# A change to a kernel

A Trainium2 kernel in raw Bass. Each change is traced through the code before it is run; then its result is given, and at the end why.

## The inputs

From the reference program:

~~~python
D_MODEL = 1024
BATCH = 1
SEQ = 1024
DEPTH = 2
CHUNK = 64
N_A_LAYERS = DEPTH // 2
N_B_LAYERS = DEPTH - N_A_LAYERS
HG_HEADS = 8
HG_EXPAND = 128
HG_F_DIM = HG_HEADS * HG_EXPAND
HG_V_DIM = D_MODEL
HG_HEAD_V = HG_V_DIM // HG_HEADS
HG_IN_DIM = 2 * HG_F_DIM + 2 * HG_V_DIM
SW_Q_HEADS = 16
SW_KV_HEADS = 4
SW_HEAD_DIM = D_MODEL // SW_Q_HEADS
SW_GROUP = SW_Q_HEADS // SW_KV_HEADS
SW_KV_DIM = SW_KV_HEADS * SW_HEAD_DIM
WINDOW = 128
WINDOW_CHUNKS = WINDOW // CHUNK
D_FF = 4 * D_MODEL
EPS = 1e-6
kernel_name = "hgrn2_yoco_swa_sink_hybrid"
_drawn_inputs = setup_inputs
def setup_inputs(seed: int = 0) -> dict:
    key = jax.random.key(seed)
    ks = jax.random.split(key, 24)
    n = lambda k, shape, s: jax.random.normal(k, shape, jnp.float32) * s
    D = D_MODEL
    return {
        "x": n(ks[0], (BATCH, SEQ, D), 1.0),
        "c": n(ks[1], (BATCH, D), 1.0),
        "ada_w": n(ks[2], (DEPTH, D, 6 * D), 0.5 * D ** -0.5),
        "ada_b": n(ks[3], (DEPTH, 6 * D), 0.02),
        "norm_mix": 1.0 + n(ks[4], (DEPTH, D), 0.02),
        "norm_mlp": 1.0 + n(ks[5], (DEPTH, D), 0.02),
        "mlp_w1": n(ks[6], (DEPTH, D, D_FF), D ** -0.5),
        "mlp_w2": n(ks[7], (DEPTH, D_FF, D), D_FF ** -0.5),
        "hg_w_in": n(ks[8], (N_A_LAYERS, D, HG_IN_DIM), D ** -0.5),
        "hg_w_out": n(ks[9], (N_A_LAYERS, HG_V_DIM, D), HG_V_DIM ** -0.5),
        "hg_g_norm": 1.0 + n(ks[10], (N_A_LAYERS, HG_HEAD_V), 0.02),
        "hg_lb_gamma": n(ks[11], (N_A_LAYERS, HG_F_DIM), 1.0),
        "kv_ada_w": n(ks[12], (D, 2 * D), 0.5 * D ** -0.5),
        "kv_ada_b": n(ks[13], (2 * D,), 0.02),
        "kv_norm": 1.0 + n(ks[14], (D,), 0.02),
        "kv_w": n(ks[15], (D, 2 * SW_KV_DIM), D ** -0.5),
        "kv_b": n(ks[16], (2 * SW_KV_DIM,), 0.02),
        "sw_w_q": n(ks[17], (N_B_LAYERS, D, SW_Q_HEADS * SW_HEAD_DIM), D ** -0.5),
        "sw_b_q": n(ks[18], (N_B_LAYERS, SW_Q_HEADS * SW_HEAD_DIM), 0.02),
        "sw_w_o": n(ks[19], (N_B_LAYERS, SW_Q_HEADS * SW_HEAD_DIM, D), (SW_Q_HEADS * SW_HEAD_DIM) ** -0.5),
        "sw_sinks": n(ks[20], (N_B_LAYERS, SW_Q_HEADS), 1.0),
        "final_norm": 1.0 + n(ks[21], (D,), 0.02),
    }
def setup_inputs(seed=0):
    import zlib
    import numpy as np
    out = dict(_drawn_inputs(seed))
    spreads = {}
    factors = {'norm_mix': 8.0,
     'norm_mlp': 4.596,
     'hg_g_norm': 8.0,
     'kv_ada_b': 8.0,
     'kv_norm': 8.0,
     'kv_b': 64.0,
     'sw_b_q': 22.281,
     'sw_sinks': 8.0,
     'final_norm': 7.791}
    for name, (base, spread) in spreads.items():
        noise = np.random.default_rng([zlib.crc32(name.encode()), seed]).standard_normal(out[name].shape)
        drawn = base * np.exp(spread * noise) if base else spread * noise
        out[name] = __import__('jax').numpy.asarray(drawn.astype(out[name].dtype))
    for name, factor in factors.items():
        out[name] = (out[name] * factor).astype(out[name].dtype)
    return out
~~~

## The kernel

This version passes the check below. Parts that the changes do not touch are left out, as marked.

~~~python
import concourse.bass as bass
from concourse import mybir
from contextlib import ExitStack
P = 128
T = 1024
D = 1024
KT = D // P
HALF = 512
NHALF = T // HALF
HEADS = 8
NCH = T // P
LEVELS = 7
# ... lines 13 to 23 left out
ADA_FIRST = 2 * D // ADA_N
PRO_STEPS = ADA_FIRST // 2 * KT
# ... lines 26 to 38 left out
SH1, SC1, G1, SH2, SC2, G2, KSH, KSC, SH1B, SC1B, G1B, SH2B, SC2B, G2B = (8 * i for i in range(14))
# ... lines 40 to 46 left out
        self.n = dict.fromkeys(("unit", "tile", "set0", "set1", "aux", "head", "ada", "red",
                                "rs", "hid", "sqadd", "xn", "h", "norm"), 0)
# ... lines 49 to 53 left out
    def add(self, name, k=1):
        self.n[name] += k
# ... lines 56 to 63 left out
def build(nc, xT, weights, ada, cols, ident_in, masks_in, outT):
# ... lines 65 to 67 left out
    with ctx:
        def sb(name, shape, dt=f32):
            return ctx.enter_context(nc.sbuf_tensor(name, shape, dt))
        def sem(name):
            return ctx.enter_context(nc.semaphore(name))
# ... lines 73 to 81 left out
        ones = sb("ones", [P, P])
# ... lines 83 to 100 left out
        q_b, k_b, f_b, fp_b, vt_b, v_b, a_b, kt_b, s_b, g_b, on_b = (z(i) for i in range(11))
        osq_b = vt_b
        o_hi = over("o_hi", 11, [P, 2, T], f32r)
        o_lo = over("o_lo", 13, [P, 2, T], f32r)
        sq_b = [z(9), z(10)]
        xn_b = sq_b
        sum_b, rb_b, diag_b = z(8), z(13), z(12)
# ... lines 108 to 111 left out
        hid_hi = over("hid_hi", 0, [P, 2, GROUP, T], f32r)
        hid_lo = over("hid_lo", 4, [P, 2, GROUP, T], f32r)
        relu_b = [z(14), z(15)]
        kT = zone[:, 0:2 * T].rearrange("p (t n) -> p t n", t=2)
        v_al = zone[:, 2 * T:4 * T].rearrange("p (j n) -> p j n", n=256)
        v_sh = zone[:, 4 * T:6 * T].rearrange("p (j n) -> p j n", n=256)
# ... lines 118 to 120 left out
        qT = zone[:, 8 * T:16 * T].rearrange("p (a n g q) -> p a n g q", a=2, g=4, q=QCH)
        acc = [ctx.enter_context(nc.psum_tensor(f"acc{s}", [P, T], f32)) for s in range(2)]
        lev = ctx.enter_context(nc.psum_tensor("lev", [P, T], f32))
        aux = ctx.enter_context(nc.psum_tensor("aux", [P, T], f32))
        h_read = sem("h_read")
        vecs_in, const_in = sem("vecs_in"), sem("const_in")
        pro_read = sem("pro_read")
        x_in = [sem(f"x_in{k}") for k in range(KT)]
        const_set = sem("const_set")
        masks_set = sem("masks_set")
        raw_in = [sem(f"raw_in{s}") for s in range(2)]
        hi_split = sem("hi_split")
        lo_split = sem("lo_split")
        acc_ready = sem("acc_ready")
        acc_free = [sem(f"acc_free{s}") for s in range(2)]
        aux_ready, aux_free = sem("aux_ready"), sem("aux_free")
        pro_in = [sem(f"pro_in{s}") for s in range(4)]
        ada_in = [sem(f"ada_in{s}") for s in range(2)]
        ada_step = sem("ada_step")
        mod_done = sem("mod_done")
        c_sig, c_act_done, lb_exp = sem("c_sig"), sem("c_act_done"), sem("lb_exp")
        lb_step = sem("lb_step")
        gain_done = sem("gain_done")
        sq_done, sq_added = sem("sq_done"), sem("sq_added")
        ms_step, ms_ready, rstd_ready = sem("ms_step"), sem("ms_ready"), sem("rstd_ready")
        xn_done, hf_done, hhi_done, h_ready = sem("xn_done"), sem("hf_done"), sem("hhi_done"), sem("h_ready")
        f_raw, gates_done = sem("f_raw"), sem("gates_done")
        q_sig, g_sig = sem("q_sig"), sem("g_sig")
        lev_ready, lev_copied, merged = sem("lev_ready"), sem("lev_copied"), sem("merged")
        state_done, a_zero = sem("state_done"), sem("a_zero")
        osq_done, osq_summed = sem("osq_done"), sem("osq_summed")
        ohi_done, o_split = sem("ohi_done"), sem("o_split")
        sqr_done, hidhi_done, hid_done = (sem(n) for n in ("sqr_done", "hidhi_done", "hid_done"))
        s_ready, p_exp, p_done, t_ready, pt_done, o_ready = (
            sem(n) for n in ("s_ready", "p_exp", "p_done", "t_ready", "pt_done", "o_ready"))
        sm_step, snk_exp, att_done, pmask = sem("sm_step"), sem("snk_exp"), sem("att_done"), sem("pmask")
        fin_done, out_done = sem("fin_done"), sem("out_done")
# ... lines 158 to 163 left out
        def half(c):
            return slice(c * HALF, (c + 1) * HALF)
# ... lines 166 to 169 left out
        for j in range(1, LEVELS + 1):
            FP_AT[2 ** j] = at
            at += T >> j
        def fprod(L):
            return f_b if L == 1 else fp_b[:, FP_AT[L]:FP_AT[L] + T // L]
        MLP_LOOP = (NGROUPS - 2) // 2
        @block.sync
        def _(eng):
            eng.dma_start(vecs[:, :], cols).then_inc(vecs_in, 16)
            for j in range(ADA_FIRST):
                if j == 2:
                    eng.dma_start(ident[:, :], ident_in).then_inc(const_in, 16)
                    eng.dma_start(stage_b, masks_in).then_inc(const_in, 16)
# ... lines 183 to 185 left out
                if j >= 4:
                    if j % 2 == 0:
                        eng.wait_ge(ada_step, KT * ((j - 4) // 2 + 1))
                    else:
                        eng.wait_ge(pro_read, (j - 4) // 2 + 1)
# ... lines 191 to 198 stand in the diff
                    eng.dma_start(raw[:, s, :], weights[i * 2 + s]).then_inc(raw_in[s], 16)
            for c in range(NHALF):
                for k in range(KT):
                    eng.wait_ge(fin_done, c * KT + k + 1)
                    eng.dma_start(outT[k][:, half(c)], out_b[k][:, half(c)]).then_inc(out_done, 16)
            eng.wait_ge(out_done, 16 * KT * NHALF)
        @block.gpsimd
        def _(eng):
            eng.memset(ones[:, :], 1.0).then_inc(const_set, 1)
            eng.memset(mhalf[:, :], -0.5).then_inc(const_set, 1)
            eng.wait_ge(const_in, 32)
            for j in range(LEVELS + 1):
                w = 64 if j < LEVELS else P
                at = j * HALF
# ... lines 213 to 221 stand in the diff
                eng.wait_ge(ms_ready, n("rs", 1))
                eng.tensor_tensor(rstd[:, s, w], ms[:, s, w], mhalf[:, w], ALU.pow)\
# ... lines 224 to 230 stand in the diff
                root()
                root()
                n.leave(3)
            root()
            for _ in range(4):
                for c in range(NHALF):
                    root(c * 4, 4)
        @block.scalar
        def _(eng):
            n = Counts()
            def split_hi(ahead=1):
                s = (n.n["unit"] + ahead) % 2
                eng.wait_ge(raw_in[s], n("unit", 8 * (ahead - s + 2), 8))
                ge(eng, acc_ready, n("tile"))
                eng.activation(w_hi[:, s, :], raw[:, s, :], ACT.Copy).then_inc(hi_split, 1)
            def load_ada():
                s = (n.n["ada"] + 1) % 2
                eng.wait_ge(ada_step, ada_count(n))
                eng.dma_start(ada_raw[:, s, :], ada[n("ada", 2 * ADA_FIRST + 1)]).then_inc(ada_in[s], 16)
            def take(s):
# ... lines 251 to 268 stand in the diff
            def modulate(i, g_row, shift_at, free, c=None):
                k = i % KT
                w = half(c) if c is not None else slice(0, T)
                eng.wait_ge(xn_done, n("xn", i + 1))
                if i == 0:
                    eng.wait_ge(gain_done, 2 * g_row + 2)
                if k >= 2:
                    eng.wait_ge(h_ready, n("h", i - 1))
                eng.activation(hf_b[k % 2][:, w], xn_b[k % 2][:, w], ACT.Identity,
                               bias=modv[:, shift_at + k:shift_at + k + 1],
                               scale=gain[:, g_row, k:k + 1]).then_inc(hf_done, 1)
                eng.wait_ge(hf_done, n("xn", i + 1))
                ge(eng, *free)
                eng.activation(h_hi[:, k, w], hf_b[k % 2][:, w], ACT.Copy).then_inc(hhi_done, 1)
            def normed(steps):
                n.add("xn", steps)
                n.add("h", steps)
            def last_two(load, end):
                split_hi()
                for c in range(NHALF):
                    for d in range(KT):
                        if load and c == 0 and d % 4 == 0:
                            load()
                        n.add(f"set{n.n['tile'] % 2}")
                        n.add("tile")
                        if c == 1 and d == KT - 1 and not end:
                            split_hi(3)
                        square(d, c)
                        if c == 1 and d == 3 and not end:
                            split_hi(2)
                        yield c, d
                    n.add("sqadd", KT)
            def norm(end, rows=None, load=None, columns=False):
                read = None
                for c, d in last_two(load, end):
                    if c == 0 and d == KT - 1:
                        read = n("tile")
                    if c == 1 and d == 4:
# ... lines 307 to 323 stand in the diff
            eng.wait_ge(lb_step, 1)
            eng.activation(small[:, 2, :], small[:, 1, :], ACT.Exp).then_inc(lb_exp, 1)
# ... lines 326 to 339 stand in the diff
                load_ada()
                if tail:
                    n.add("aux")
                    eng.wait_ge(aux_ready, n("aux"))
# ... lines 344 to 346 left out
                if not tail:
                    split_hi(2)
# ... lines 349 to 354 left out
            def acc_now():
                return acc[set_now()][:, :]
            def slot_q(tail):
                if tail:
                    split_hi()
                load_ada()
                if tail:
                    n.add("aux")
                    eng.wait_ge(aux_ready, n("aux"))
# ... lines 364 to 383 left out
            def slot_g():
# ... lines 385 to 387 left out
                eng.wait_ge(aux_ready, n("aux"))
# ... lines 389 to 416 left out
            eng.wait_ge(aux_ready, n("aux"))
# ... lines 418 to 420 left out
            eng.wait_ge(aux_ready, n("aux"))
# ... lines 422 to 448 left out
            def slot_b(ada_too):
                if ada_too:
                    load_ada_or_stop()
                slot_m(4)
            def mlp(ada_too, end, rows=None):
                def first(g):
                    for un in range(GROUP):
                        slot_a(ada_too, un, g)
                def second(g):
                    slot_b(ada_too)
                    if ada_too:
                        n.add("aux")
                    slot_b(ada_too)
                first(0)
                first(1)
                second(0)
                with eng.Fori(0, MLP_LOOP) as i:
                    n.enter(i, MLP_TWO_ADA if ada_too else MLP_TWO)
                    for g in (1, 2):
                        first(g + 1)
                        second(g)
                    n.leave(MLP_LOOP)
# ... lines 471 to 481 stand in the diff
                dst = kT[:, j, :] if j < 2 else vt2_b[j - 2]
                eng.activation(dst, acc_now(), ACT.Identity, bias=col("kvb", j))\
# ... lines 484 to 492 stand in the diff
                v = (v_al, v_sh)[w]
                m = 8 - w
# ... lines 495 to 539 left out
            def o_hi_part(p):
                for k in range(4 * p, 4 * p + 4):
                    eng.wait_ge(att_done, 8 * p + 8)
                    eng.wait_ge(acc_ready, q_tiles)
# ... lines 544 to 563 left out
        def _(eng):
            n = Counts()
            def mm6(out, wh, wl, rh, rl, start, stop):
                for w, r, a, b in ((wh, rh, start, False), (wh, rl, False, False), (wl, rh, False, stop)):
                    for c in range(NHALF):
                        ins = eng.matmul(out[:, c * HALF:(c + 1) * HALF], w,
                                         r[:, c * HALF:(c + 1) * HALF], start=a, stop=b)
                return ins
            def mm3(out, wh, wl, rh, rl, start, stop, c):
                w = half(c)
                eng.matmul(out[:, w], wh, rh[:, w], start=start, stop=False)
                eng.matmul(out[:, w], wh, rl[:, w], start=False, stop=False)
                return eng.matmul(out[:, w], wl, rh[:, w], start=False, stop=stop)
            def unit(parts_hi, parts_lo, tiles=1, ready=None, inject=None, release=False):
                s = n.n["unit"] % 2
                eng.wait_ge(lo_split, n("unit", 1))
                kn = KT // tiles
                for d in range(tiles):
                    st = n.n["tile"] % 2
                    ge(eng, acc_free[st], n(f"set{st}"))
                    for k in range(kn):
                        sub = d * kn + k
                        if inject and sub in inject:
                            inject[sub]()
# ... lines 588 to 590 left out
                        ins = mm6(acc[st], w_hi[:, s, at:at + P], w_lo[:, s, at:at + P],
                                  parts_hi(k), parts_lo(k), k == 0, k == kn - 1)
                        if release and k < kn - 1:
                            ins.then_inc(h_read, 1)
                    ins.then_inc(acc_ready, 1)
                    n.add("tile")
                    n.add(f"set{st}")
# ... lines 598 to 626 stand in the diff
                for c in range(NHALF):
                    for d in range(KT):
                        un = d // 4
                        if c == 0 and d % 4 == 0:
                            eng.wait_ge(lo_split, n("unit", un + 1))
                        if c == 1 and d == 0 and columns:
                            columns()
                        if c == 1 and d == 2:
                            square_sums(0)
                        if c == 1 and d == 5:
                            spread(0)
                        st = n.n["tile"] % 2
                        ge(eng, acc_free[st], n(f"set{st}"))
                        su = (s + un) % 2
                        for k in range(2):
                            if ready and c == 0 and d == 0:
                                ready(k)
                            at = (k * 4 + d % 4) * P
                            ins = mm3(acc[st], w_hi[:, su, at:at + P], w_lo[:, su, at:at + P],
                                      parts_hi(k), parts_lo(k), k == 0, k == 1, c)
                        ins.then_inc(acc_ready, 1)
                        n.add("tile")
                        n.add(f"set{st}")
                n.add("unit", 2)
            def h_hi_k(k):
                return h_hi[:, k, :]
            def h_lo_k(k):
                return h_lo[:, k, :]
            def aux_take():
                ge(eng, aux_free, n("aux"))
                n.add("aux")
            def square_sums(c):
                eng.wait_ge(sq_added, n("sqadd", KT))
                n.add("sqadd", KT)
                aux_take()
                for j in range(NCH // 2):
                    at = c * HALF + j
                    ins = eng.matmul(aux[:, at:at + 1], sum_b[:, c * HALF + j * P:c * HALF + (j + 1) * P],
                                     ones[:, 0:1], start=True, stop=True)
                ins.then_inc(aux_ready, 1)
            def spread(c):
# ... lines 668 to 674 stand in the diff
                for j in range(4):
                    ins = eng.matmul(aux[:, at + j:at + j + 1], ada_acc[:, s, j * P:(j + 1) * P],
                                     ones[:, 0:1], start=True, stop=True)
# ... lines 678 to 681 left out
            aux_take()
            for j in range(ADA_FIRST):
                if j % 2 == 0:
                    eng.wait_ge(ada_step, KT * (j // 2 + 1))
                    for at in (2 * j, 2 * j + 1):
                        ins = eng.matmul(aux[:, at:at + 1], pro_acc[:, at * P:(at + 1) * P],
                                         ones[:, 0:1], start=True, stop=True)
                else:
                    eng.wait_ge(pro_in[j % 4], 16 * (j // 4 + 1))
                    for m in range(2):
                        at = 2 * j + m
                        for k in range(KT):
                            w = k * ADA_N + m * P
# ... lines 695 to 711 stand in the diff
                    eng.wait_ge(acc_free[1], n("set1"))
                    eng.wait_ge(gates_done, n("head", 2, 2))
                    ge(eng, lev_copied, n("head", 0, 8))
                    for c in range(NCH):
                        ins = eng.matmul(lev[:, c * P:(c + 1) * P], k_b[:, c * P:(c + 1) * P],
                                         q_b[:, c * P:(c + 1) * P], start=True, stop=True)
                else:
# ... lines 719 to 722 left out
                    for c in range(NCH):
                        right = halves(q_b[:, c * P:(c + 1) * P], L)[:, :, 1, :]
                        at = bank * HALF + c * 64
# ... lines 726 to 728 left out
            def turn_8(src, m=NCH, first=0):
                aux_take()
                for c in range(m):
                    ins = eng.transpose(aux[:, c * P:(c + 1) * P],
                                        src[:, first + c * P:first + (c + 1) * P], ident[:, :])
                ins.then_inc(aux_ready, 1)
            def turn_v():
                eng.wait_ge(acc_free[0], n("set0"))
# ... lines 737 to 740 left out
            def updates():
                aux_take()
                for c in range(NCH - 1):
                    eng.matmul(aux[:, c * P:(c + 1) * P], kt_b[:, c * P:(c + 1) * P],
                               v_b[:, c * P:(c + 1) * P], start=True, stop=True)
                ada_sums(T - 4).then_inc(aux_ready, 1)
            def head_out():
                eng.wait_ge(lev_copied, n("head", 0, 8))
                aux_take()
                for c in range(NCH):
                    ins = eng.matmul(aux[:, c * P:(c + 1) * P], a_b[:, c * P:(c + 1) * P],
# ... lines 752 to 755 left out
                ins.then_inc(aux_ready, 1)
            def turn_o():
                turn_8(on_b)
            def out_pair(first_wait):
                def ready(d, k):
                    if d == 0 and k == 0:
                        eng.wait_ge(o_split, first_wait)
                for _ in range(2):
                    unit(lambda k: o_hi[:, k, :], lambda k: o_lo[:, k, :], 4, ready)
# ... lines 765 to 771 stand in the diff
                    levels = {3: lambda: scores(0), 5: lambda: scores(1), 7: lambda: scores(2)}
                    if not (first and e == 0):
                        levels[1] = turn_o
                    unit(h_hi_k, h_lo_k, 1, None, levels)
                    if e == 0 and not first:
                        out_pair(n("head"))
                    unit(h_hi_k, h_lo_k, 1, None,
# ... lines 779 to 790 left out
            turn_o()
            eng.wait_ge(o_split, HEADS)
            last_two(lambda k: o_hi[:, k, :], lambda k: o_lo[:, k, :])
# ... lines 794 to 800 stand in the diff
                        n.add("hid")
                        if ada_too:
                            n.add("ada")
                def second(par, behind, sums):
                    for un in range(2):
# ... lines 806 to 810 left out
                        if ada_too:
                            n.add("ada")
                def sums():
                    aux_take()
                    ada_sums(0).then_inc(aux_ready, 1)
                s = sums if ada_too else None
                first(0)
                first(1)
                second(0, GROUP, s)
                with eng.Fori(0, MLP_LOOP) as i:
                    n.enter(i, MLP_TWO_ADA if ada_too else MLP_TWO)
                    for g in (1, 2):
                        first(g + 1)
                        second(g % 2, GROUP, s)
                    n.leave(MLP_LOOP)
                par = (NGROUPS - 1) % 2
                last_two(lambda k: hid_hi[:, par, k, :], lambda k: hid_lo[:, par, k, :],
                         lambda k: eng.wait_ge(hid_done, n("hid", k + 1 - GROUP)), s)
# ... lines 829 to 835 stand in the diff
            def turn_values(t, w):
                for st in range(2):
                    eng.wait_ge(acc_free[st], v_sets[st])
                turn_8(vt2_b[t], 8 - w, w * QCH)
            unit(h_hi_k, h_lo_k, 1, lambda d, k: eng.wait_ge(h_ready, n("h", k + 1)))
            n.add("h", KT)
            for t in range(KV_TILES):
                unit(h_hi_k, h_lo_k, 1, None,
                     {2: lambda: turn_values(t, 0), 5: lambda: turn_values(t, 1)})
            unit(h_hi_k, h_lo_k)
            q_sets = [[n.n["set0"] + 2 * p, n.n["set1"] + 2 * p] for p in range(2)]
# ... lines 847 to 915 left out
        def _(eng):
            n = Counts()
            def split_lo(ahead=1):
                s = (n.n["unit"] + ahead) % 2
                eng.wait_ge(hi_split, n("unit", ahead + 1))
                eng.tensor_tensor(w_lo[:, s, :], raw[:, s, :], w_hi[:, s, :].bitcast(f32), ALU.subtract)\
                   .then_inc(lo_split, 1)
            def take(wait=True):
                if wait:
                    eng.wait_ge(acc_ready, n("tile", 1))
# ... lines 926 to 929 left out
            def ada_unit():
# ... lines 931 to 934 left out
                for k in range(ADA_KH):
# ... lines 936 to 940 left out
                    else:
                        eng.wait_ge(ada_step, ada_steps(k))
                        ins = eng.scalar_tensor_tensor(out=dst, in0=src, scalar=cv, in1=dst,
                                                       op0=ALU.mult, op1=ALU.add)
                    ins.then_inc(ada_step, 1)
                n.add("ada")
            def ada_steps(k):
                return n("ada", PRO_STEPS + k, ADA_KH)
# ... lines 949 to 953 left out
            def stream(gate_at, d, c=None):
                s = take()
                w = half(c) if c is not None else slice(0, T)
                eng.scalar_tensor_tensor(out=x[:, d, w], in0=acc[s][:, w],
# ... lines 958 to 967 stand in the diff
                       .then_inc(sq_added, 2)
                else:
                    eng.wait_ge(sq_added, n("sqadd", k))
                    eng.tensor_tensor(sum_b[:, w], sum_b[:, w], sq_b[k % 2][:, w], ALU.add)\
                       .then_inc(sq_added, 1)
            def mean(first=0, width=8, at=0):
                s = n.n["rs"] % 2
                n.add("aux")
                eng.wait_ge(aux_ready, n("aux"))
                eng.tensor_scalar(ms[:, s, first:first + width], aux[:, at:at + width], 1.0 / D, EPS,
                                  ALU.mult, ALU.add).then_inc(ms_ready, 1)
            def diagonal(first=0, width=8):
                s = n.n["rs"] % 2
                eng.wait_ge(rstd_ready, n("rs", 1))
                n.add("rs")
                eng.tensor_tensor(diag_b[:, first * P:(first + width) * P]
                                  .rearrange("p (c t) -> p c t", t=P),
                                  ident[:, :].rearrange("p (o t) -> p o t", o=1)
                                  .broadcast_to([P, width, P]),
                                  rstd[:, s, first:first + width].rearrange("p (c o) -> p c o", o=1)
                                  .broadcast_to([P, width, P]),
                                  ALU.mult).then_inc(aux_free, 1)
                n.add("aux")
            def rb_ready():
                eng.wait_ge(aux_free, n("aux"))
            def normed(steps):
                n.add("h", steps)
                n.add("xn", steps)
            def xn_step(i, c=None):
                k = i % KT
                w = half(c) if c is not None else slice(0, T)
                if k >= 2:
                    eng.wait_ge(hf_done, n("xn", i - 1))
                eng.tensor_tensor(xn_b[k % 2][:, w], x[:, k, w], rb_b[:, w], ALU.mult)\
                   .then_inc(xn_done, 1)
            def lo_step(i, c=None):
                k = i % KT
                w = half(c) if c is not None else slice(0, T)
                eng.wait_ge(hhi_done, n("h", i + 1))
                eng.tensor_tensor(h_lo[:, k, w], hf_b[k % 2][:, w], h_hi[:, k, w].bitcast(f32),
                                  ALU.subtract).then_inc(h_ready, 1)
            def last_two(gate_at, ada_too=False, columns=None, set_gains=None, between=None):
                for d in range(KT):
                    stream(gate_at, d, 0)
                    if d == 0:
                        split_lo()
                    add_square(d - 1, 0)
                    if d % 4 == 1 and ada_too:
                        ada_unit()
                add_square(KT - 1, 0)
                n.add("sqadd", KT)
                for d in range(KT):
                    if d == 5:
# ... lines 1021 to 1026 stand in the diff
                            columns()
                            eng.wait_ge(aux_free, n("aux"))
                        if set_gains:
                            set_gains()
                    if d == 1:
# ... lines 1032 to 1058 stand in the diff
                    xn_step(i, 1)
                    if i > KT:
                        lo_step(i - 1, 1)
                lo_step(2 * KT - 1, 1)
                normed(2 * KT)
# ... lines 1064 to 1085 left out
            for j in range(0, ADA_FIRST, 2):
                eng.wait_ge(pro_in[j % 4], 16 * (j // 4 + 1))
                dst = pro_acc[:, j * ADA_N:(j + 1) * ADA_N]
                for k in range(KT):
                    src = pro_b[j % 4][:, k * ADA_N:(k + 1) * ADA_N]
                    if k == 0:
                        ins = eng.tensor_scalar(dst, src, cact[:, 0:1], None, ALU.mult)
                    else:
                        eng.wait_ge(ada_step, j // 2 * KT + k)
# ... lines 1095 to 1126 stand in the diff
                    eng.tensor_tensor(q_b, q_b, f_b, ALU.mult).then_inc(merged, 1)
                    return
                L = 2 ** (j - 2)
# ... lines 1130 to 1134 left out
                nb = T // (2 * L)
# ... lines 1136 to 1139 left out
            def keep(j):
                if j == 0:
                    eng.copy_predicated(a_b, masks[:, LEVELS * HALF:], lev[:, :]).then_inc(lev_copied, 1)
# ... lines 1143 to 1145 left out
                eng.copy_predicated(
                    halves(a_b, L)[:, :, 1, :],
                    masks[:, (j - 1) * HALF:j * HALF].rearrange("p (b l) -> p b l", l=L),
                    lev[:, bank * HALF:(bank + 1) * HALF].rearrange("p (b l) -> p b l", l=L))\
                   .then_inc(lev_copied, 1)
            def states():
                n.add("aux")
                eng.wait_ge(aux_ready, n("aux"))
                mod_cols(T - 4).then_inc(mod_done, 1)
# ... lines 1155 to 1180 left out
            def gate_out():
                n.add("aux")
                eng.wait_ge(acc_free[1], n("set1"))
                eng.wait_ge(aux_ready, n("aux"))
# ... lines 1185 to 1221 left out
            def slot_i(tail):
# ... lines 1223 to 1226 left out
                else:
                    eng.wait_ge(a_zero, 1)
                eng.wait_ge(gates_done, n("head", 2, 2))
                eng.wait_ge(acc_free[1], n("set1"))
# ... lines 1231 to 1280 left out
            def mlp(ada_too, gate_at, end):
# ... lines 1282 to 1288 left out
                def first(g):
# ... lines 1290 to 1300 left out
                def second():
                    for un in range(2):
                        for d in range(4):
# ... lines 1304 to 1310 left out
                            if un == 0 and d == 2 and ada_too:
                                group_cols()
                        n.add("unit")
                def group_cols():
                    n.add("aux")
                    eng.wait_ge(aux_ready, n("aux"))
                    mod_cols(0).then_inc(aux_free, 1)
                first(0)
                first(1)
                second()
                with eng.Fori(0, MLP_LOOP) as i:
                    n.enter(i, MLP_TWO_ADA if ada_too else MLP_TWO)
                    for g in (1, 2):
                        first(g + 1)
# ... lines 1325 to 1328 left out
                gains(2, "kvn", KSC)
                gains(3, "mix1", SC1B)
            mlp(True, G2, lambda columns: norm(G2, True, columns, attention_gains))
# ... lines 1332 to 1352 stand in the diff
            def maxima(b):
                eng.wait_ge(s_ready, b + 1)
                if b % 8 == 0:
# ... lines 1356 to 1387 left out
            def heads_out(b):
                p, m = b // 8, b % 8
                eng.wait_ge(o_ready, b + 1)
                eng.tensor_copy(qT[:, p, 2 * m:2 * m + 2, :, :].rearrange("p c g q -> p (c g q)"),
                                aux[:, 0:HALF]).then_inc(att_done, 1)
# ... lines 1393 to 1459 left out
def kernel(**inputs):
# ... lines 1461 to 1507 left out
    def columns(v):
# ... lines 1509 to 1513 left out
    parts = dict(c=columns(a["c"][0]), mix0=columns(a["norm_mix"][0]), mix1=columns(a["norm_mix"][1]),
# ... lines 1515 to 1540 left out
~~~

## The check

Each version is built for the chip and then run in the instruction-level simulator with its race detector on. The run must end, and the outputs must be finite and agree with the reference within bounds. A version can fail by a data race, a semaphore race, a deadlock, NaN or inf, wrong values, a read of memory that it has not written, or a refusal by the build. The simulator fills memory that was never written with NaN and refuses most reads of bytes that still belong to an earlier tile.

## Change 1, to the kernel above

~~~diff
--- before.py
+++ after.py
@@ -191,8 +191,9 @@
                 eng.dma_start(pro_b[j % 4].rearrange("p (h n) -> p h n", h=2),
                               ada[2 * j:2 * j + 2].rearrange("h p n -> p h n"))\
                    .then_inc(pro_in[j % 4], 16)
-            for k in range(KT):
-                eng.dma_start(x[:, k, :], xT[k]).then_inc(x_in[k], 16)
+            for c in range(NHALF):
+                for k in range(KT):
+                    eng.dma_start(x[:, k, half(c)], xT[k][:, half(c)]).then_inc(x_in[k], 16)
             with eng.Fori(1, N_UNITS // 2) as i:
                 for s in range(2):
                     eng.wait_ge(lo_split, i * 2 + (s - 1))
@@ -213,9 +214,6 @@
                 eng.tensor_copy(masks[:, at:at + NCH * w].rearrange("p (c m) -> p c m", c=NCH),
                                 stage_b[:, j * 64:j * 64 + w].rearrange("p (o m) -> p o m", o=1)
                                 .broadcast_to([P, NCH, w])).then_inc(masks_set, 1)
-            eng.wait_ge(ada_step, PRO_STEPS)
-            eng.wait_ge(aux_ready, 1)
-            eng.memset(a_b, 0.0).then_inc(a_zero, 1)
             n = Counts()
             def root(first=0, width=8):
                 s, w = n.n["rs"] % 2, slice(first, first + width)
@@ -224,7 +222,11 @@
                    .then_inc(rstd_ready, 1)
                 n.add("rs")
             eng.wait_ge(const_set, 2)
-            root()
+            for c in range(NHALF):
+                root(c * 4, 4)
+            eng.wait_ge(ada_step, PRO_STEPS)
+            eng.wait_ge(aux_ready, 1)
+            eng.memset(a_b, 0.0).then_inc(a_zero, 1)
             root()
             with eng.Fori(0, 3) as i:
                 n.enter(i, dict(rs=2))
@@ -251,18 +253,18 @@
                 eng.wait_ge(acc_ready, n("tile", 1))
                 n.add("tile")
                 n.add(f"set{s}")
-            def square(k, c=None):
-                w = half(c) if c is not None else slice(0, T)
-                if c is None:
-                    eng.wait_ge(x_in[k], 16)
+            def square(k, c, loaded=False):
+                w = half(c)
+                if loaded:
+                    eng.wait_ge(x_in[k], 16 * (c + 1))
                 else:
                     st = (n.n["tile"] + 1) % 2
                     eng.wait_ge(acc_free[st], n(f"set{st}"))
                 if k >= 2:
                     eng.wait_ge(sq_added, n("sqadd", k - 1))
                 eng.activation(sq_b[k % 2][:, w], x[:, k, w], ACT.Square).then_inc(sq_done, 1)
-            def spread(c=None):
-                w = half(c) if c is not None else slice(0, T)
+            def spread(c):
+                w = half(c)
                 n.add("aux", 2)
                 eng.wait_ge(aux_ready, n("aux"))
                 eng.activation(rb_b[:, w], aux[:, w], ACT.Copy).then_inc(aux_free, 1)
@@ -307,17 +309,20 @@
                         if columns:
                             n.add("aux")
                         spread(0)
-                    if c == 1 and d in (4, 5) and rows:
-                        modulate(d - 4, *rows, (acc_ready, read), 0)
+                        if rows:
+                            modulate(0, *rows, (acc_ready, read), 0)
                 n.add("unit", 2)
                 if end:
                     spread(1)
-                    return
-                for i in range(2, KT):
-                    modulate(i, *rows, (acc_ready, read), 0)
-                spread(1)
+                else:
+                    finish_norm(1, rows, (acc_ready, read), (acc_ready, n("tile")))
+            def finish_norm(first, rows, free_0, free_1):
+                for i in range(first, KT):
+                    modulate(i, *rows, free_0, 0)
+                    if i == KT - 2:
+                        spread(1)
                 for i in range(KT, 2 * KT):
-                    modulate(i, *rows, (acc_ready, n("tile")), 1)
+                    modulate(i, *rows, free_1, 1)
                 normed(2 * KT)
             eng.wait_ge(vecs_in, 16)
             eng.activation(small[:, 0, :], col("c", 0, 8), ACT.Sigmoid).then_inc(c_sig, 1)
@@ -326,14 +331,13 @@
             eng.dma_start(ada_raw[:, 0, :], ada[2 * ADA_FIRST]).then_inc(ada_in[0], 16)
             split_hi(0)
             split_hi(1)
-            for k in range(KT):
-                square(k)
-            n.add("sqadd", KT)
+            for c in range(NHALF):
+                for k in range(KT):
+                    square(k, c, True)
+                n.add("sqadd", KT)
             n.add("aux")
-            spread()
-            for k in range(KT):
-                modulate(k, 0, SH1, (acc_ready, 0))
-            normed(KT)
+            spread(0)
+            finish_norm(0, (0, SH1), (acc_ready, 0), (acc_ready, 0))
             def slot_f(tail):
                 if tail:
                     split_hi()
@@ -471,11 +475,15 @@
                 norm(end, rows, load_ada_or_stop if ada_too else None, ada_too)
             mlp(True, False, (2, KSH))
             for j in range(4):
-                if j > 1:
+                if j == 2:
                     split_hi()
                 if j == 3:
-                    for k in range(5):
-                        modulate(k, 3, SH1B, (h_read, k + 1))
+                    for k in range(KT):
+                        modulate(k, 3, SH1B, (h_read, k + 1) if k < KT - 1 else
+                                 (acc_ready, n("tile", 1)))
+                        if k == 1:
+                            split_hi()
+                    normed(KT)
                 take(n.n["tile"] % 2)
                 if j == 0:
                     split_hi(2)
@@ -484,9 +492,6 @@
                    .then_inc(acc_free[set_now()], 1)
                 n.add("unit")
             split_hi(1)
-            for k in range(5, KT):
-                modulate(k, 3, SH1B, (acc_ready, n("tile")))
-            normed(KT)
             def turn_v(t, w):
                 n.add("aux")
                 eng.wait_ge(aux_ready, n("aux"))
@@ -598,29 +603,26 @@
                 if inject and KT in inject:
                     inject[KT]()
                 n.add("unit")
-            def two_units(in_halves, inject=None):
+            def two_units(inject):
                 s = n.n["unit"] % 2
-                eng.wait_ge(lo_split, n("unit", 2))
                 for st in range(2):
                     ge(eng, acc_free[st], n(f"set{st}"))
                 st = n.n["tile"] % 2
-                parts = NHALF if in_halves else 1
-                for c in range(parts):
+                for c in range(NHALF):
                     for k in range(KT):
-                        if inject and c == 0 and k in inject:
+                        if c == 0 and k in inject:
                             inject[k]()
                         eng.wait_ge(h_ready, n("h", c * KT + k + 1))
                         at = k * P
                         for e in range(2):
+                            if c == 0 and k == 0:
+                                eng.wait_ge(lo_split, n("unit", e + 1))
                             se, te = (s + e) % 2, (st + e) % 2
                             wh, wl = w_hi[:, se, at:at + P], w_lo[:, se, at:at + P]
-                            if in_halves:
-                                ins = mm3(acc[te], wh, wl, h_hi_k(k), h_lo_k(k), k == 0, k == KT - 1, c)
-                            else:
-                                ins = mm6(acc[te], wh, wl, h_hi_k(k), h_lo_k(k), k == 0, k == KT - 1)
-                            if k == KT - 1 and c == parts - 1:
+                            ins = mm3(acc[te], wh, wl, h_hi_k(k), h_lo_k(k), k == 0, k == KT - 1, c)
+                            if k == KT - 1 and c == NHALF - 1:
                                 ins.then_inc(acc_ready, 1)
-                for name, m in (("tile", 2), ("unit", 2), ("set0", 1), ("set1", 1), ("h", parts * KT)):
+                for name, m in (("tile", 2), ("unit", 2), ("set0", 1), ("set1", 1), ("h", NHALF * KT)):
                     n.add(name, m)
             def last_two(parts_hi, parts_lo, ready=None, columns=None):
                 s = n.n["unit"] % 2
@@ -668,7 +670,7 @@
                 aux_take()
                 eng.matmul(aux[:, half(c)], ones[:, :], diag_b[:, half(c)], start=True, stop=True)\
                    .then_inc(aux_ready, 1)
-            second_half = {2: lambda: square_sums(1), 6: lambda: spread(1)}
+            second_half = {3: lambda: square_sums(1), 6: lambda: spread(1)}
             def ada_sums(at):
                 s = n.n["red"] % 2
                 eng.wait_ge(ada_step, n("red", PRO_STEPS + 4 * ADA_KH, 4 * ADA_KH))
@@ -695,17 +697,8 @@
                             ins = eng.matmul(aux[:, at:at + 1], pro_b[j % 4][:, w:w + P],
                                              cact[:, k:k + 1], start=k == 0, stop=k == KT - 1)
                     ins.then_inc(pro_read if j < ADA_FIRST - 1 else aux_ready, 1)
-            aux_take()
-            eng.wait_ge(sq_added, KT)
-            n.add("sqadd", KT)
-            for c in range(NCH):
-                ins = eng.matmul(aux[:, c:c + 1], sum_b[:, c * P:(c + 1) * P], ones[:, 0:1],
-                                 start=True, stop=True)
-            ins.then_inc(aux_ready, 1)
-            aux_take()
-            for c in range(NHALF):
-                ins = eng.matmul(aux[:, half(c)], ones[:, :], diag_b[:, half(c)], start=True, stop=True)
-            ins.then_inc(aux_ready, 1)
+            square_sums(0)
+            spread(0)
             eng.wait_ge(const_in, 32)
             def scores(j):
                 if j == 0:
@@ -765,7 +758,7 @@
             def pair(first):
                 for e in range(2):
                     if first and e == 0:
-                        two_units(False)
+                        two_units(second_half)
                     else:
                         unit(h_hi_k, h_lo_k, 1, None, {2: turn_k, 5: updates})
                         unit(h_hi_k, h_lo_k, 1, None, {2: head_out})
@@ -794,7 +787,7 @@
             def mlp(ada_too):
                 def first(g):
                     if g == 0:
-                        two_units(True, second_half)
+                        two_units(second_half)
                     for _ in range(GROUP):
                         if g:
                             unit(h_hi_k, h_lo_k)
@@ -829,7 +822,7 @@
                 if ada_too:
                     n.add("ada", 2)
             mlp(True)
-            two_units(True, second_half)
+            two_units(second_half)
             unit(h_hi_k, h_lo_k)
             unit(h_hi_k, h_lo_k, release=True)
             v_sets = n.n["set0"], n.n["set1"]
@@ -958,10 +951,10 @@
                                          scalar=modv[:, gate_at + d:gate_at + d + 1], in1=x[:, d, w],
                                          op0=ALU.mult, op1=ALU.add)\
                    .then_inc(acc_free[s], 1)
-            def add_square(k, c=None):
+            def add_square(k, c):
                 if k < 1:
                     return
-                w = half(c) if c is not None else slice(0, T)
+                w = half(c)
                 eng.wait_ge(sq_done, n("sqadd", k + 1))
                 if k == 1:
                     eng.tensor_tensor(sum_b[:, w], sq_b[0][:, w], sq_b[1][:, w], ALU.add)\
@@ -1021,6 +1014,8 @@
                         rb_ready()
                         between(0)
                     stream(gate_at, d, 1)
+                    if d == KT - 1:
+                        between(3)
                     add_square(d - 1, 1)
                     if d == 0:
                         if columns:
@@ -1032,27 +1027,33 @@
                         mean(0, 4)
                     if d == 3:
                         diagonal(0, 4)
-                    if d >= 5:
+                    if d in (5, 6):
                         between(d - 4)
                 add_square(KT - 1, 1)
                 n.add("sqadd", KT)
                 n.add("unit", 2)
             def norm(gate_at, ada_too=False, columns=None, set_gains=None):
                 def step(i):
-                    if i == 3:
+                    if i == 0:
+                        xn_step(0, 0)
+                        split_lo(2)
+                    elif i == 1:
+                        xn_step(1, 0)
+                    elif i == 2:
+                        lo_step(0, 0)
+                    else:
                         split_lo(3)
+                last_two(gate_at, ada_too, columns, set_gains, step)
+                finish_norm(2)
+            def finish_norm(first):
+                for i in range(first, KT):
                     xn_step(i, 0)
                     if i:
                         lo_step(i - 1, 0)
-                    if i == 0:
-                        split_lo(2)
-                last_two(gate_at, ada_too, columns, set_gains, step)
-                step(4)
-                mean(4, 4, HALF)
-                step(5)
-                step(6)
-                diagonal(4, 4)
-                step(7)
+                    if i == 4:
+                        mean(4, 4, HALF)
+                    if i == 6:
+                        diagonal(4, 4)
                 lo_step(KT - 1, 0)
                 rb_ready()
                 for i in range(KT, 2 * KT):
@@ -1095,32 +1096,31 @@
                         ins = eng.scalar_tensor_tensor(out=dst, in0=src, scalar=cact[:, k:k + 1],
                                                        in1=dst, op0=ALU.mult, op1=ALU.add)
                     ins.then_inc(ada_step, 1)
-            for k in range(1, 4):
-                add_square(k)
+                if j in (2, 4):
+                    split_lo(j // 2 - 1)
+            for k in range(1, KT):
+                add_square(k, 0)
+            n.add("sqadd", KT)
+            for k in range(1, 3):
+                add_square(k, 1)
             n.add("aux")
             eng.wait_ge(aux_ready, n("aux"))
             eng.tensor_tensor(modv[:, 0:16], aux[:, 0:16], col("adab", 0, 16), ALU.add)\
                .then_inc(aux_free, 1)
             eng.wait_ge(aux_free, n("aux"))
             gains(0, "mix0", SC1)
-            split_lo(0)
-            add_square(4)
-            add_square(5)
-            split_lo(1)
-            add_square(6)
-            add_square(7)
+            for k in range(3, 5):
+                add_square(k, 1)
+            eng.wait_ge(const_in, 32)
+            mean(0, 4)
+            add_square(5, 1)
+            diagonal(0, 4)
+            for k in range(6, KT):
+                add_square(k, 1)
             n.add("sqadd", KT)
-            eng.wait_ge(const_in, 32)
-            mean()
-            diagonal()
             rb_ready()
             eng.wait_ge(masks_set, LEVELS + 1)
-            for k in range(KT):
-                xn_step(k)
-                if k:
-                    lo_step(k - 1)
-            lo_step(KT - 1)
-            normed(KT)
+            finish_norm(0)
             def merge(j):
                 if j == 1:
                     eng.wait_ge(lev_ready, n("head", 1, 8))
@@ -1332,21 +1332,20 @@
             for j in range(4):
                 if j == 0:
                     split_lo(2)
-                if j > 1:
+                if j == 2:
                     split_lo()
                 if j == 3:
-                    for k in range(5):
+                    for k in range(KT):
                         xn_step(k)
                         if k:
                             lo_step(k - 1)
+                        if k == 2:
+                            split_lo()
+                    lo_step(KT - 1)
+                    normed(KT)
                 take(False)
                 n.add("unit")
             split_lo()
-            for k in range(5, KT):
-                xn_step(k)
-                lo_step(k - 1)
-            lo_step(KT - 1)
-            normed(KT)
             n.add("aux", 4)
             def blocks(buf):
                 return buf.rearrange("p (j n) -> p j n", n=P)
~~~

### Trace

1. The hunks, in order.
- Sync: the load of `x[:, k, :]` becomes two loads per k, `half(0)` for all k and then `half(1)` for all k, each with `.then_inc(x_in[k], 16)`.
- GpSimd: the first `root()` becomes `root(0,4)` and `root(4,4)`, ahead of the `a_b` memset and its two waits.
- ScalarE: `square` takes c and `loaded` and waits `16 * (c + 1)`. `spread` always takes c. `finish_norm` is shared between the prologue and the MLP norm, and the key/value modulates are gathered at j == 3.
- TensorE: `two_units` always works in halves with injections and waits `lo_split` per unit. `square_sums(1)` moves to k = 3. The prologue uses `square_sums(0)` and `spread(0)`.
- VectorE: `add_square` takes c, `between` is rearranged, `finish_norm` is added, `split_lo` moves into the ada loop, and the key/value steps are gathered.

2. Input loads. Question: can `eng.wait_ge(x_in[k], 16 * (c + 1))` pass on the wrong increments? Take k = 0. The sync queue issues DMA A (`x[:, 0, 0:512]`, +16 on `x_in[0]`), then A-loads for k = 1..7, then DMA B (`x[:, 0, 512:1024]`, +16 on the same `x_in[0]`). Between A and B the new lines contain no wait, neither on `x_in` nor on any consumer. Both can therefore be in flight.

3. ScalarE's first square waits `x_in[0] >= 16`. The Trainium skill's DMA page says a DMA's 16 is a count of engines that finish independently, that completion is not FIFO per issuing engine, and that with two DMAs in flight on one semaphore an intermediate multiple of 16 can be reached by a mixture. With, say, 13 from A and 3 from B, the value is 16 while A's last three engines are still writing. The read of `x[:, 0, 0:512]` would then meet bytes that have not landed.

4. Does anything close this? Issue order on the sync queue does not order completion. Seven other loads lie between A and B for one k, but that is distance, not an edge. The second wait, 32, is sound, since both must be complete. The first one is not. Before the change, `x_in[k]` took one increment and one wait value.

5. Comparison with the other DMA semaphores, to see whether the count of 16 is a pattern elsewhere. `const_in` takes two loads and is waited at 32, the total. `pro_in[j % 4]` is reused only after `ada_step` or `pro_read`, which follow its consumer. `raw_in[s]` is reissued after `lo_split`. `out_done` is waited at the full `16 * KT * NHALF`. None waits at a partial total with both loads in flight, so `x_in` stands alone here.

6. aux order in the prologue. TensorE takes: column sums (ready 1), `square_sums(0)` (2), `spread(0)` (3), `square_sums(1)` (4), `spread(1)` (5). ScalarE adds 1 and then 2 in `spread(0)`, waiting for 3, and then 5. VectorE: 1 for modv, `mean` waits 2, `diagonal` brings the count to 3, the second `mean` waits 4. The counts agree.

7. Could the injections deadlock? `square_sums(1)` at k = 3 follows `h_ready` 3, produced by `lo_step(2)` in trip i = 3. VectorE asks for `mean(4, 4, HALF)` after i = 4, so the producer is reachable. `spread(1)` at k = 6 follows `h_ready` 6, from `lo_step(5)` in trip i = 6, just before `diagonal(4, 4)`. ScalarE runs `modulate(6)`, then `spread(1)`, then `modulate(7)`. `xn_step(7)` needs `hf_done` 6, already met. No cycle.

8. GpSimd. `root(0,4)` needs `ms_ready` 1 and `root(4,4)` needs 2, both given by `mean` without needing `a_zero`. The `rs` count rises by 2 in both GpSimd and VectorE where it rose by 1, so the slots still agree. Eight head roots remain: one, three trips of two, one. The memset keeps both waits, and `slot_i` shows `eng.wait_ge(a_zero, 1)`. Which other buffers share z(6) cannot be told in full from the printed lines.

9. `sq_b` and `xn_b` are the same bytes. `xn_step(0, 0)` writes columns 0..511 after all c = 0 adds, which sit earlier on VectorE and were waited through `sq_added` and the `rstd` chain. Squares for c = 1 write columns 512..1023. Half 1 of `xn_step` comes after `rb_ready`, which follows the sums of half 1. No overlap.

10. MLP norm. In the second half VectorE does xn 0 before stream 5, xn 1 after it, `lo_step(0)` after stream 6, `split_lo(3)` after stream 7. ScalarE runs `modulate(0)` after `square(4)`, then squares 5 and 6, then `split_hi(3)` before `square(7)`. `modulate(0)` waits for xn 0, which needs only `spread(0)`, issued earlier on ScalarE. `split_lo(3)` waits a split whose own wait is the tile that stream 7 takes. This runs through.

11. Key/value part. At j == 3 ScalarE does modulates 0 and 1, then `split_hi()`, whose slot belonged to the preceding unit; `ge(eng, acc_ready, n("tile"))` covers that read. `h_hi` row k is overwritten after `(h_read, k + 1)` for k < 7, and row 7 after the next `acc_ready`. VectorE's `split_lo()` after `lo_step(1)` matches. Closed.

12. `two_units` waits `lo_split` for unit 0 and unit 1 just before each one's first matmul; `mm3` uses start at k = 0 for each half, and each half is its own bank of 512 fp32. Sound.

13. Weighing. The only fault found is in `x_in[k]`: the wait at 16 can be met by either of two unordered DMA increments. That is a semaphore race, present in the program's structure for all eight k at the first squares. The stale read of x is its consequence. A race detector that tracks increments should report it as such; one that treated the queue as FIFO would let it through. The forecast is a semaphore race.

Verdict before the run: it fails with a semaphore race (chance of passing: 12 in 100).

### Result

The version failed with a semaphore race.

~~~text
SemaphoreRace: Activation (I-217) waits for semaphore $104 x_in0 >= 16, which can be met by SP (I-73) (incremented it to 16) and also by SP (I-81) (incremented it to 32): on hardware the wait may pass after either.
~~~

## Trying a fix

Step 3 found this fault: Activation I-217 waits for `x_in0 >= 16`, while SP I-73 raises it to 16 and SP I-81, the half-1 load of k = 0, to 32. Each of the 16 loads can be given its own semaphore; that keeps all of them in flight without a wait on SP.

~~~diff
--- before.py
+++ after.py
@@ -126,5 +126,5 @@
         vecs_in, const_in = sem("vecs_in"), sem("const_in")
         pro_read = sem("pro_read")
-        x_in = [sem(f"x_in{k}") for k in range(KT)]
+        x_in = [sem(f"x_in{k}") for k in range(NHALF * KT)]
         const_set = sem("const_set")
         masks_set = sem("masks_set")
@@ -194,5 +194,5 @@
             for c in range(NHALF):
                 for k in range(KT):
-                    eng.dma_start(x[:, k, half(c)], xT[k][:, half(c)]).then_inc(x_in[k], 16)
+                    eng.dma_start(x[:, k, half(c)], xT[k][:, half(c)]).then_inc(x_in[c * KT + k], 16)
             with eng.Fori(1, N_UNITS // 2) as i:
                 for s in range(2):
@@ -257,5 +257,5 @@
                 w = half(c)
                 if loaded:
-                    eng.wait_ge(x_in[k], 16 * (c + 1))
+                    eng.wait_ge(x_in[c * KT + k], 16)
                 else:
                     st = (n.n["tile"] + 1) % 2
~~~

Each entry of `x_in` now receives one increment of 16 and is waited for at 16, so no second load can satisfy a wait. The eight added semaphores take the printed list from number 104 to about 180, under 256 unless left-out lines add many. The prologue's `aux`, `sqadd` and `rs` counts agree on the engines. What remains is a fault in left-out code, such as another use of `x_in` or a buffer sharing bytes with `a_b`. Chance of passing: 87 in 100.

The patched version passed the check.

The run confirms that the version with one semaphore per load passes; the patched version was not run on a chip. The patch cures the fault and gives up nothing but eight more semaphores: no wait is added on SP, and all 16 loads may still be in flight. The printed lines show no other place to mend. That no left-out line uses `x_in` in the old way was a guess the pass supports. No run tested the other hunks alone.

## Why change 1 failed

The deciding rule comes from the Trainium skill's DMA page: a load's 16 is a count of engines that finish independently, so two loads in flight on one semaphore can fill 16 together before either has landed. By that page a chip could square bytes of `half(0)` that have not landed; that harm is not run. Before the change, one whole-row load per `x_in[k]` protected these lines.

The trace in hindsight. The forecast was right. Steps 2 and 3 decided it, and they hold. The counts in steps 6 and 7 recount correctly, though they rely on the left-out bodies of `Counts` and `ge`; step 5 leaves out `ada_in`, whose waits are not printed. The patched version passes with the other changed lines unaltered, so the doubts closed in steps 6 to 12 produce no report in the simulator; that settles nothing about the chip.

To carry over. When one load is split into several that signal the same semaphore, check every wait below the full total. Such a wait is sound when the loads it does not count are issued after that wait, or after the loads it counts have landed. Otherwise the loads it counts need a semaphore that no other load in flight raises. Loads that are only ever waited for together, at their full total, may share one.
